# A change to a kernel

A Trainium2 kernel in raw Bass. Each change is traced through the code before it is run; then its result is given, and at the end why.

## The inputs

From the reference program:

~~~python
D_MODEL = 2048
BATCH = 1
SEQ = 512
DEPTH = 1
CTX_LEN = 256
GRID_W = 64
EPS = 1e-6
MIX_W = D_MODEL
HY_W = D_MODEL // 4
MLA_HEADS = 8
MLA_DN = 128
MLA_DR = 64
MLA_DV = 128
MLA_W = MLA_HEADS * MLA_DV
Q_RANK = D_MODEL // 4
KV_RANK = D_MODEL // 8
POOL_W = D_MODEL // 4
POOL_WINDOWS = (2, 4, 8, 16)
N_POOL_GROUPS = len(POOL_WINDOWS)
POOL_GROUP = POOL_W // N_POOL_GROUPS
SHORT_CONV = 3
FILTER_EMB = 33
FILTER_BANDS = (FILTER_EMB - 1) // 2
FILTER_HIDDEN = 64
DECAY_TARGET = 1e-2
FAST_DECAY = 0.3
SLOW_DECAY = 1.5
ROPE_BASE = 10000.0
Q_BLOCK = 128
ATTN_SCALE = (MLA_DN + MLA_DR) ** -0.5
OFF_HY = 0
OFF_HY_G = OFF_HY + 3 * HY_W
OFF_Q = OFF_HY_G + HY_W
OFF_KV = OFF_Q + Q_RANK
OFF_KR = OFF_KV + KV_RANK
OFF_MLA_G = OFF_KR + MLA_DR
OFF_POOL = OFF_MLA_G + MLA_W
OFF_POOL_G = OFF_POOL + POOL_W
N_IN = OFF_POOL_G + POOL_W
kernel_name = "hybrid_hyena_mla_pool_prefix_dit"
~~~

The reference program's inputs, by name, type and shape:

~~~text
x: float32 [1, 512, 2048]
c: float32 [1, 2048]
ctx: float32 [1, 256, 2048]
c_ctx: float32 [2048]
norm_g: float32 [1, 2048]
w_ada: float32 [1, 2048, 6144]
b_ada: float32 [1, 6144]
w_in: float32 [1, 2048, 4928]
hy_conv_w: float32 [1, 3, 1536]
hy_conv_b: float32 [1, 1536]
hf_w1: float32 [1, 33, 64]
hf_b1: float32 [1, 64]
hf_freq: float32 [1, 64]
hf_w2: float32 [1, 64, 64]
hf_b2: float32 [1, 64]
hf_w3: float32 [1, 64, 2048]
hy_bias: float32 [1, 2, 512]
q_norm_g: float32 [1, 512]
w_uq: float32 [1, 512, 1536]
kv_norm_g: float32 [1, 256]
w_ukv: float32 [1, 256, 2048]
w_pool: float32 [1, 4, 128, 128]
pool_scale: float32 [1, 512]
w_out: float32 [1, 2048, 2048]
final_norm_g: float32 [2048]
~~~

## The kernel

This version passes the check below. Parts that the changes do not touch are left out, as marked.

~~~python
import math
from contextlib import ExitStack
import numpy as np
import concourse.bass as bass
from concourse import mybir
F32 = mybir.dt.float32
F32R = mybir.dt.float32r
ALU = mybir.AluOpType
ACT = mybir.ActivationFunctionType
AX = mybir.AxisListType
P = 128
D = 2048
KT = D // P
L = 512
LC = 256
LK = L + LC
EPS = 1e-6
HEADS, DN, DR, DV = 8, 128, 64, 128
SCALE = (DN + DR) ** -0.5
HF = L // 2
P_BSH, P_BSC, P_NG = 0, 16, 32
P_CW, P_CB, P_HB, P_QG, P_KG, P_PS = 48, 84, 96, 104, 108, 110
# ... lines 23 to 25 left out
U_COLS = U_KV + 3 * LK
A_TILES = 5
B_GROUPS = 17
# ... lines 29 to 43 stand in the diff
SIDES = (1, 7, 6, 4, 2, 5, 3)
# ... lines 45 to 57 left out
def backbone(nc, mem, t, out):
    U, UG, at = mem["U"], mem["UG"], mem["at"]
    ident, ones, eps = mem["ident"], mem["ones"], mem["eps"]
    with ExitStack() as ctx:
# ... lines 62 to 68 left out
        mod, scale_bias = alloc("mod", 4 * KT), alloc("scale_bias", KT)
        nrm, small, shift_cols = alloc("nrm", 8), alloc("hy_small", 8), alloc("shift_cols", 8)
        psum = ctx.enter_context(nc.psum_tensor("pp", [P, 8, 512], F32))
        ps = [psum[:, i, :] for i in range(8)]
        AW = A_TILES * P
        FREE = 43.75
        h_hi, h_lo = at("h_hi", FREE, KT * L, F32R), at("h_lo", FREE + 16, KT * L, F32R)
        wb_hi = at("w_hi", FREE + 32, 2 * 1024, F32R)
        wb_raw, wb_lo = at("w_raw", FREE + 36, KW * 1024), at("w_lo", FREE + 36, KW * 1024, F32R)
        TAB, TMP = FREE + 42, FREE + 54
        c_in_place, tmp, rstd, rstd_c = at("c_raw", TAB, KT * LC), at("h_tmp", TAB + 8, 2 * LK), at("rstd", TAB + 11, L), at("rstd_c", TMP, LC)
        a_hi, a_lo = at("a_hi", FREE + 14, 2 * L, F32R), at("a_lo", FREE + 30, 2 * L, F32R)
        spread = at("silu_spread", FREE + 13, 32 * KT)
        shift_x, shift_c = at("shift_x", TMP + 0.5, AW), at("shift_c", TMP + 1.75, 3 * P)
# ... lines 83 to 89 stand in the diff
        inv_hi, inv_raw, inv_lo = at("inv_hi", TAB + 3, L, F32R), at("inv_raw", TAB + 7, L), at("inv_lo", TAB + 7, L, F32R)
        by_time = [at(f"y_by_time{x}", p, L) for x, p in enumerate((TAB + 8, TAB + 10))]
        last_hi, last_raw, last_lo = at("last_hi", 42.75, 256, F32R), at("last_raw", 43.25, 256), at("last_lo", 43.25, 256, F32R)
        T = at("temps", TMP, 5 * L)
# ... lines 94 to 96 left out
        steps_ = at("filter_steps", FREE, 4 * L)
# ... lines 98 to 127 left out
        out_tmp, ss, rs = at("out_tmp", TAB + 16, L), at("row_sums", 24.5, 16), at("row_scale", 24.625, 12)
# ... lines 129 to 131 left out
        gain = UG[:, 4 * L:12 * L].rearrange("p (k f c) -> p k f c", f=2, c=256)[:, :, 1, :]
# ... lines 133 to 141 left out
            return t["w_out"][4 * (2 * half + b) + ((1, 2)[c] if side else (0, 3)[c]), :, :]
# ... lines 143 to 153 stand in the diff
            return T[:, i * L:(i + 1) * L]
        def u(i):
            return U[:, i * L:(i + 1) * L]
        def ug(i):
            return UG[:, i * L:(i + 1) * L]
        def conv_raw(i):
            return ug(4 + i % 4) if i < 8 else (u(12), u(6), u(7), u(12))[i - 8]
# ... lines 161 to 224 left out
        x_in = [sem(f"x_in{i}") for i in range(4)]
        ident_in, cond_in, const = sem("ident_in"), sem("cond_in"), sem("const")
        ada_in = [sem(f"ada_in{s}") for s in range(3)]
        wa_in = [sem(f"wa_in{s}") for s in range(2)]
        wb_in = [sem(f"wb_in{s}") for s in range(KW)]
        gate_in = [sem(f"gate_in{s}") for s in range(2)]
        silu_done = sem("silu_done")
        sq_done, sum_done = sem("sq_done"), sem("sum_done")
        c_in = [sem(f"c_in{i}") for i in range(2)]
        csq, csum_done, row_sums, a_scaled = sem("ctx_sq"), sem("ctx_sum"), sem("weight_row_sums"), sem("a_scaled")
        a_hi_done, a_lo_done = sem("a_hi_done"), sem("a_lo_done")
        root_done = sem("root_done")
        ada_mm, rows_done, comb_mm = sem("ada_mm"), sem("rows_done"), sem("comb_mm")
        mod_done, mod_scale, first_x_in, scaled = sem("mod_done"), sem("mod_scale"), sem("first_x_in"), sem("scaled")
        h_hi_done, h_lo_done = sem("h_hi_done"), sem("h_lo_done")
        wa_hi_done, wa_lo_done = sem("wa_hi_done"), sem("wa_lo_done")
        mmA_done, evA_done = sem("mmA_done"), sem("evA_done")
# ... lines 242 to 256 left out
        by_time_done = sem("by_time_done")
# ... lines 258 to 263 stand in the diff
        nrm_done, nrm_hi, nrm_lo = sem("nrm_done_a"), sem("nrm_hi"), sem("nrm_lo")
# ... lines 265 to 283 left out
        def x_there(eng, k):
            if k == 0:
                eng.wait_ge(first_x_in, 16)
            else:
                eng.wait_ge(x_in[k // 2 % 4], 16 * (k // 8) + 16)
# ... lines 289 to 297 left out
        def _(eng):
            eng.dma_start(first_in[:], t["first"]).then_inc(cond_in, 16)
# ... lines 300 to 307 stand in the diff
                eng.dma_start(c_in_place[:, p * L:(p + 1) * L], t["cT"][:, p * L:(p + 1) * L]).then_inc(c_in[p % 2], 16)
            def load_ada(b):
                if b >= 3:
                    eng.wait_ge(ada_mm, b - 2)
                dst, src = (ada[b % 3][:, 0:2048], t["w_scale"][b]) if b < EARLY else (ada[b % 3][:], t["w_ada"][b - EARLY])
                eng.dma_start(dst, src).then_inc(ada_in[b % 3], 16)
            def load_wa(j):
                if j >= 2:
# ... lines 316 to 334 stand in the diff
                if j in X_STEPS:
# ... lines 336 to 348 left out
            def load_decay(e):
# ... lines 350 to 364 stand in the diff
                slot = n - 2
# ... lines 366 to 395 left out
                if slot == 46:
                    eng.wait_ge(evA_done, 8)
# ... lines 398 to 403 left out
                if slot == 63:
                    eng.wait_ge(pool_done, 4)
                    eng.dma_start(gate_rows_[:], t["b_gate"].to_broadcast([P, D])).then_inc(gate_in[0], 16)
            def load(p, part, signal):
# ... lines 408 to 441 left out
            for n in range(4, 28):
# ... lines 443 to 448 left out
                if n == 9:
                    eng.wait_ge(side_made, 4)
                    eng.wait_ge(mix_lo, 8)
                    eng.dma_start(gain, t["gain"].to_broadcast([P, D]).rearrange("p (k c) -> p k c", c=256)).then_inc(gain_in, 16)
            for i, tok in enumerate(LAST_TOKENS):
# ... lines 454 to 461 left out
                else:
# ... lines 463 to 467 left out
                    eng.dma_start(out[rows, 1536:D], y_block(tok, 3)).then_inc(stored, 16)
            eng.wait_ge(stored, 208)
        @block.gpsimd
        def _(eng):
# ... lines 472 to 490 left out
            for j in range(KT):
# ... lines 492 to 497 left out
                eng.tensor_tensor(hi[:, AW - DR:AW], raw[:, 4 * P:AW - DR], hi[:, 4 * P:AW - DR], ALU.subtract).then_inc(wa_lo_done, 1)
# ... lines 499 to 514 left out
            for i, x in enumerate((prob(0), q_square(0))):
# ... lines 516 to 522 stand in the diff
            def first_side(c):
# ... lines 524 to 528 left out
            for g in range(4):
# ... lines 530 to 546 left out
                eng.wait_ge(pool_done, g + 1)
# ... lines 548 to 554 stand in the diff
                        eng.wait_ge(s_mm, n)
# ... lines 556 to 602 left out
        def _(eng):
            eng.dma_start(feats, t["feats"]).then_inc(feat_in, 16)
            eng.dma_start(mem["ident"][:], t["ident"]).then_inc(ident_in, 16)
            def first_tokens(j):
# ... lines 607 to 610 left out
                eng.wait_ge(mod_scale, j + 1)
                eng.activation(a_hi[:, s * L:(s + 1) * L], x_tile(j), ACT.Copy, scale=mod[:, 4 * j + 2:4 * j + 3]).then_inc(a_hi_done, 1)
                c_there(eng, j)
                eng.activation(lane(c_hi, s, LC, LC), c_tile(j), ACT.Copy, scale=mod[:, 4 * j + 3:4 * j + 4]).then_inc(a_hi_done, 1)
            def token_square(k):
# ... lines 616 to 619 left out
                eng.activation(tmp[:, s * LK:s * LK + L], x_tile(k), ACT.Square).then_inc(sq_done, 1)
            def context_square(k):
                c_there(eng, k)
                if k >= 2:
                    eng.wait_ge(csum_done, k - 1)
                s = k % 2
                eng.activation(tmp[:, s * LK + L:(s + 1) * LK], c_tile(k), ACT.Square).then_inc(csq, 1)
            def token_root(r):
                eng.wait_ge(sum_mm, r + 1)
                eng.activation(tmp[:, r * LC:(r + 1) * LC], ps[7][:, 256:512], ACT.Sqrt, bias=eps[:, 0:1], scale=1.0 / D).then_inc(root_done, 1)
            def tokens(k):
# ... lines 631 to 639 stand in the diff
                eng.activation(rows[:, a:256], ps[7][:, a:256], ACT.Copy).then_inc(rows_done, 1)
            def shift_of(k, at_column):
# ... lines 642 to 648 stand in the diff
                               scale=par[:, P_NG + j:P_NG + j + 1]).then_inc(mod_scale, 1)
                if j >= EARLY:
                    shift_of(j, 0)
            def late_shifts():
                eng.wait_ge(comb_mm, LATE + 1)
                for k in range(EARLY):
                    shift_of(k, 2 * k)
            def rows_of_w(j):
                eng.wait_ge(wa_in[j % 2], 16 * (j // 2) + 16)
                if j >= 2:
                    eng.wait_ge(mmA_done, j - 1)
                eng.activation(lane(wa_hi, j % 2, AW - DR, AW), wa_raw(j)[:, 0:AW - DR], ACT.Copy).then_inc(wa_hi_done, 1)
            eng.wait_ge(cond_in, 16)
            eng.activation(silu_c[:], cond, ACT.Silu).then_inc(silu_done, 1)
            eng.wait_ge(silu_done, 1)
            eng.wait_ge(const, 3)
            eng.activation(spread[:].rearrange("p (k r) -> p k r", r=32)[:, :, 0:2],
                           silu_c[:].rearrange("p (k r) -> p k r", r=2), ACT.Copy).then_inc(silu_done, 1)
# ... lines 667 to 669 left out
            eng.activation(nrm[:, 0:1], eps[:, 0:1], ACT.Sin)
            rows_out(0)
            rows_of_w(0)
            eng.wait_ge(const, 4)
            modulation(0)
# ... lines 675 to 681 stand in the diff
                first_tokens(j + 1)
                if j == 1:
                    sine(1)
                    eng.activation(nrm[:, 0:1], eps[:, 0:1], ACT.Sqrt)
# ... lines 686 to 698 left out
                    token_square(2 * p + 1)
# ... lines 700 to 708 stand in the diff
                eng.wait_ge(wb_in[n % KW], 16 * (n // KW) + 16)
# ... lines 710 to 712 left out
            def convolved(i, bank, signal, count):
                eng.activation(conv_raw(i), bank, ACT.Copy).then_inc(signal, 1)
                eng.wait_ge(signal, count)
                centre(i)
# ... lines 717 to 722 stand in the diff
                eng.activation(U[:, U_KV + i * LK + L:U_KV + (i + 1) * LK],
                               ps[5 + i // 2][:, (i % 2) * LC:(i % 2 + 1) * LC], ACT.Copy).then_inc(evA_done, 1)
            def context_shift(i):
                eng.wait_ge(a_scaled, 3 + i)
                x = U[:, U_KV + i * LK:U_KV + (i + 1) * LK]
                eng.activation(x[:, 0:L], x[:, 0:L], ACT.Identity, bias=shift_cols[:, 2 + i:3 + i], scale=1.0)
                eng.activation(x[:, L:LK], x[:, L:LK], ACT.Identity, bias=shift_cols[:, 5 + i:6 + i], scale=1.0).then_inc(evA_done, 1)
            def evacuate(e):
                bank = ps[e % 2][:]
                eng.wait_ge(tile_mm, e + 1)
                if e < 6 or 10 <= e < 14:
# ... lines 734 to 743 left out
                    if e == 13:
                        eng.activation(conv_raw(i), bank, ACT.Copy).then_inc(ev_done, 1)
# ... lines 746 to 758 left out
            def last_centre():
                eng.wait_ge(conv_done, 11)
                eng.wait_ge(ev_done, 14)
                eng.activation(conv_out(11), conv_raw(11), ACT.Identity, bias=par[:, P_CB + 11:P_CB + 12],
                               scale=par[:, P_CW + 23:P_CW + 24]).then_inc(centre_done, 1)
            def hidden_high():
                eng.wait_ge(mlp_sin, 2)
                eng.activation(h2[0:64, :], sines[1], ACT.Copy).then_inc(mlp_sin, 1)
# ... lines 767 to 798 left out
            def biased(n):
                o = n // 2
                eng.wait_ge(tr_done, 2 * n + 2)
                for c in (2 * (n % 2), 2 * (n % 2) + 1):
                    eng.activation(u(c), u(c), ACT.Copy, scale=par[:, P_HB + 4 * o + c:P_HB + 4 * o + c + 1]).then_inc(bias_done, 1)
# ... lines 804 to 813 left out
            def context_squares():
                eng.wait_ge(y_done, 12)
                eng.wait_ge(evA_done, 8)
# ... lines 817 to 823 stand in the diff
                eng.wait_ge(nrm_done, 2)
                eng.wait_ge(kr_done, 1)
                for i in range(4):
# ... lines 827 to 833 stand in the diff
                eng.wait_ge(kr_done, 2)
                eng.activation(kr_hi[:], k_rope, ACT.Copy).then_inc(kr_cut, 1)
                for i in range(2):
                    eng.activation(kv_hi[:, i * LK:(i + 1) * LK], kv_t(i), ACT.Copy).then_inc(nrm_hi, 1)
# ... lines 838 to 878 left out
            def exp(n):
# ... lines 880 to 883 left out
                eng.activation(prob(n % 3).rearrange("p (a b) -> p a b", a=2), psum[:, 2 * (n % 2):2 * (n % 2) + 2, 0:384], ACT.Exp,
                               bias=st[:, 4 * s + 1:4 * s + 2], scale=SCALE, accum_out=st[:, 4 * s + 2:4 * s + 3]).then_inc(e_done, 1)
# ... lines 886 to 925 left out
            def hold(u, b):
                eng.wait_ge(wo_mm, chunk_of(u, b, 1) + 1)
                for i, x in enumerate((product1 if u == 1 else product7)[b]):
                    eng.activation(x[:], ps[BANKS[u][b] + i][:], ACT.Copy, scale=-1.0).then_inc(held, 1)
            def row_squares(tok, b):
# ... lines 931 to 934 left out
                eng.activation(out_tmp[:], y_block(tok, b), ACT.Square, accum_out=ss[:, 4 * tok + b:4 * tok + b + 1]).then_inc(osq_done, 1)
            def last_root(i):
# ... lines 937 to 939 left out
                eng.activation(rs[:, 3 * tok + 1:3 * tok + 2], ss[:, 4 * tok + 3:4 * tok + 4], ACT.Sqrt, bias=rs[:, 3 * tok:3 * tok + 1],
                               scale=1.0 / D).then_inc(root_done, 1)
            def last_scale(i):
# ... lines 943 to 945 left out
                for b in range(2):
# ... lines 947 to 977 stand in the diff
# ... lines 978 to 982 left out
                if n == 3:
# ... lines 984 to 989 stand in the diff
# ... lines 990 to 1012 left out
                for o in range(2):
# ... lines 1014 to 1018 left out
                    if f == 5:
                        eng.wait_ge(norm_mm, o + 1)
                        eng.activation(small[:, 0:4], ps[7][:, 0:4], ACT.Sqrt, bias=eps[:, 0:1], scale=0.5).then_inc(norm_root, 1)
                    for half, c in ((0, n - TC[o]), (1, n - TC[o] - 4)):
# ... lines 1023 to 1026 left out
                        if c == 1:
# ... lines 1028 to 1033 stand in the diff
                    evacuate(2 * (n // 4))
# ... lines 1035 to 1151 left out
        def _(eng):
# ... lines 1153 to 1157 left out
            eng.memset(ones[:], 1.0).then_inc(const, 1)
            eng.memset(eps[:], EPS).then_inc(const, 1)
# ... lines 1160 to 1163 left out
            def first_tokens(j):
                s = j % 2
                m = mod[:, 4 * j:4 * j + 4]
                eng.wait_ge(a_hi_done, 2 * j + 1)
                eng.scalar_tensor_tensor(out=a_lo[:, s * L:(s + 1) * L], in0=x_tile(j), scalar=m[:, 2:3], in1=a_hi[:, s * L:(s + 1) * L],
                                         op0=ALU.mult, op1=ALU.subtract).then_inc(a_lo_done, 1)
            def first_context(j):
                s = j % 2
                m = mod[:, 4 * j:4 * j + 4]
                eng.wait_ge(a_hi_done, 2 * j + 2)
# ... lines 1174 to 1181 stand in the diff
                    eng.memset(shift_c[:, 3 * P - DR:3 * P], 0.0)
                for dst, x, sh in ((shift_x[:, 0:AW - DR], w[:, 0:AW - DR], mod[:, 4 * j:4 * j + 1]),
                                   (shift_c[:, 0:3 * P - DR], w[:, 2 * P:AW - DR], mod[:, 4 * j + 1:4 * j + 2])):
                    if j == EARLY:
                        ins = eng.tensor_scalar(dst, x, sh, None, ALU.mult)
                    else:
                        eng.wait_ge(row_sums, shifts_of(j) - 1)
                        ins = eng.scalar_tensor_tensor(out=dst, in0=x, scalar=sh, in1=dst, op0=ALU.mult, op1=ALU.add)
                ins.then_inc(row_sums, 1)
            def square_sum(k):
                s = k % 2
                eng.wait_ge(sq_done, k + 1)
                if k == 0:
                    eng.tensor_copy(rstd[:], tmp[:, 0:L]).then_inc(sum_done, 1)
                else:
                    eng.wait_ge(sum_done, k)
                    eng.tensor_tensor(rstd[:], rstd[:], tmp[:, s * LK:s * LK + L], ALU.add).then_inc(sum_done, 1)
            def first_context_sum(k):
                s = k % 2
                eng.wait_ge(csq, k + 1)
                if k == 0:
                    eng.tensor_copy(rstd_c[:], tmp[:, L:LK]).then_inc(csum_done, 1)
                else:
                    eng.wait_ge(csum_done, k)
                    eng.tensor_tensor(rstd_c[:], rstd_c[:], tmp[:, s * LK + L:(s + 1) * LK], ALU.add).then_inc(csum_done, 1)
            def token_reciprocal(r):
# ... lines 1208 to 1229 stand in the diff
                x = U[:, U_KV + i * LK:U_KV + (i + 1) * LK]
                eng.tensor_tensor(x[:, 0:L], x[:, 0:L], rstd[:], ALU.mult)
                eng.tensor_tensor(x[:, L:LK], x[:, L:LK], tmp[:, L:LK], ALU.mult).then_inc(a_scaled, 1)
            def hidden(layer):
                a = arg
                eng.wait_ge(mlp_mm, layer + 1)
                bias = hf[0:64, 128:129] if layer == 0 else hf[0:64, 130:131]
                eng.tensor_scalar(a, ps[6][0:64, :], bias, hf[0:64, 129:130], ALU.add, ALU.mult).then_inc(mlp_arg, 1)
# ... lines 1238 to 1250 left out
            for j in range(KT - 1):
# ... lines 1252 to 1271 left out
                if j >= 12:
                    tokens(2 * j - 24)
                    tokens(2 * j - 23)
# ... lines 1275 to 1283 stand in the diff
            def gate_rows(k):
# ... lines 1285 to 1293 left out
            def gate_rows_done():
                eng.wait_ge(comb_mm, KT + 2)
# ... lines 1296 to 1300 left out
            def neighbour_taps(i):
                src, dst = conv_raw(i), conv_out(i)
                eng.wait_ge(centre_done, i + 1)
                link(eng.scalar_tensor_tensor(out=dst[:, 1:L], in0=src[:, 0:L - 1], scalar=par[:, P_CW + i:P_CW + i + 1],
                                              in1=dst[:, 1:L], op0=ALU.mult, op1=ALU.add))
                eng.scalar_tensor_tensor(out=dst[:, 0:L - 1], in0=src[:, 1:L], scalar=par[:, P_CW + 24 + i:P_CW + 25 + i],
                                         in1=dst[:, 0:L - 1], op0=ALU.mult, op1=ALU.add).then_inc(conv_done, 1)
# ... lines 1308 to 1368 left out
            def butterflies(n):
# ... lines 1370 to 1372 left out
                to = T[:, 0:4 * L].rearrange("p (m x f c) -> p m f x c", m=2, x=2, f=2)
# ... lines 1374 to 1425 left out
            def context_reciprocal(part):
                eng.wait_ge(root_done, 5)
# ... lines 1428 to 1433 left out
            def key_cosine():
                eng.wait_ge(rope_in, 32 + 64)
                eng.wait_ge(evA_done, 8)
# ... lines 1437 to 1461 left out
            def context_low():
                for i in range(2):
                    eng.wait_ge(nrm_hi, i + 1)
                    eng.tensor_tensor(kv_lo[:, i * LK:(i + 1) * LK], kv_t(i), kv_hi[:, i * LK:(i + 1) * LK], ALU.subtract).then_inc(nrm_lo, 1)
# ... lines 1466 to 1584 left out
            def row_mean(i):
# ... lines 1586 to 1589 left out
                eng.tensor_scalar(r, r, 1.0 / D, EPS, ALU.mult, ALU.add).then_inc(row_sum, 1)
            def last_blocks(i):
                tok = LAST_TOKENS[i]
                r = rs[:, 3 * tok:3 * tok + 3]
                eng.wait_ge(root_done, i + 7)
# ... lines 1595 to 1610 left out
            for n in range(4 * B_GROUPS):
# ... lines 1612 to 1623 left out
                if n == 0:
                    tokens(8)
                    tokens(9)
                    scale(10)
                    scale(11)
                    tokens(10)
                    tokens(11)
                    scale(12)
                    scale(13)
                if n == 1:
                    tokens(12)
                    tokens(13)
                    scale(14)
                    scale(15)
# ... lines 1638 to 1645 stand in the diff
                    fixed_low(2)
# ... lines 1647 to 1650 left out
                    eng.tensor_tensor(h2[64:128, :], sines[1], h2[0:64, :], ALU.subtract).then_inc(mlp_sin, 1)
# ... lines 1652 to 1658 stand in the diff
                    if 0 <= f < 4:
# ... lines 1660 to 1682 left out
                if n == 8:
# ... lines 1684 to 1690 stand in the diff
                if n in (36, 37, 38):
# ... lines 1692 to 1716 left out
                if n in (59, 60):
                    eng.wait_ge(root_done, 6)
# ... lines 1719 to 1862 left out
        def _(eng):
            def at_work(n):
                for _ in range(n):
# ... lines 1866 to 1874 stand in the diff
                    if b == 0 and kk == 8:
                        at_work(1)
                        eng.wait_ge(hf_in, 16)
                    strip = kk % 4
                    mm = eng.matmul(ps[7][32 * strip:32 * strip + 32, 256 - n:256], spread[:, 32 * kk:32 * kk + 32],
                                    ada[b % 3][:, kk * n:(kk + 1) * n], start=kk < 4, stop=kk >= KT - 4,
                                    tile_position=(0, 32 * strip))
                mm.then_inc(ada_mm, 1)
            def combine(b):
                eng.wait_ge(rows_done, b + 1)
                if b >= EARLY:
                    eng.matmul(ps[7][:, 0:2], rows[:, 0:P], comb[:], start=True, stop=True)
                eng.matmul(ps[7][:, 2:4], rows[:, P:2 * P], comb[:], start=True, stop=True).then_inc(comb_mm, 1)
# ... lines 1888 to 1907 left out
                return mm
# ... lines 1909 to 1922 stand in the diff
                    eng.wait_ge(feat_in, 16)
# ... lines 1924 to 1930 left out
            eng.wait_ge(silu_done, 2)
            ada_vectors(0)
# ... lines 1933 to 1935 left out
            for j in range(KT):
# ... lines 1937 to 1944 left out
                for i in range(A_TILES):
# ... lines 1946 to 1950 left out
                    if j == 0 and i == 1:
                        combine(1)
                        hidden(1)
# ... lines 1954 to 1973 stand in the diff
                hh, hl = h_hi[:, kk * L:(kk + 1) * L], h_lo[:, kk * L:(kk + 1) * L]
# ... lines 1975 to 1979 left out
            def half_chunk(n, part):
# ... lines 1981 to 1985 left out
                if c == 0:
                    if g:
                        eng.wait_ge(ev_done, 2 * g - 1 + part)
                    else:
                        eng.wait_ge(evA_done, 1 + part)
# ... lines 1991 to 2005 left out
            def taps(o, l):
# ... lines 2007 to 2013 left out
                else:
                    eng.wait_ge(evA_done, 5)
                    eng.wait_ge(root_done, 4)
# ... lines 2017 to 2044 left out
            def gate_sums():
# ... lines 2046 to 2050 left out
                mm.then_inc(comb_mm, 1)
# ... lines 2052 to 2106 left out
            def unturned(n):
                eng.wait_ge(by_time_done, 2 * n + 2)
                eng.wait_ge(f_done, 4 * (n // 2) + 4)
                for c in range(2):
                    for times in range(4):
                        a = times % 2 * 256 + c * P
                        mm = eng.transpose(ps[2 + 2 * (n % 2) + c][:, times * P:(times + 1) * P], by_time[times // 2][:, a:a + P], ident[:])
# ... lines 2114 to 2119 stand in the diff
                        taps(o, f)
# ... lines 2121 to 2136 left out
                if n == 44:
                    eng.wait_ge(nsum_done, 3)
                    for x in (sum_hi, sum_lo):
                        eng.matmul(ps[4][:], ones[:].bitcast(F32R), x[:, 0:L], start=x is sum_hi, stop=x is not sum_hi)
                        mm = eng.matmul(ps[5][:, 0:LC], ones[:].bitcast(F32R), x[:, L:LK], start=x is sum_hi, stop=x is not sum_hi)
                    mm.then_inc(sum_mm, 1)
                if n == 57:
                    eng.wait_ge(nsum_done, 6)
                    for x in (sum_hi, sum_lo):
# ... lines 2146 to 2151 stand in the diff
            def both(hi, lo, a, n, rows=slice(None)):
# ... lines 2153 to 2342 left out
        def at(name, tile, cols, dt=F32):
            return nc.alloc_sbuf_tensor_at(name, [P, cols], dt, offset=base + int(tile * 2048))
        mem["at"], mem["UG"], mem["U"] = at, alloc("UG", KT * L), alloc("U", U_COLS)
        backbone(nc, mem, t, out)
def layout(inputs):
# ... lines 2348 to 2351 left out
    par = np.concatenate([
        cols(b_ada[:D], 16), cols(b_ada[D:2 * D], 16), cols(f["norm_g"][0], 16),
        cols(f["hy_conv_w"][0], 36), cols(f["hy_conv_b"][0], 12), cols(f["hy_bias"][0], 8),
        cols(f["q_norm_g"][0], 4), cols(f["kv_norm_g"][0], 2), cols(f["pool_scale"][0], 4)], axis=1)
# ... lines 2356 to 2358 left out
    k_rope = w_in[:, o_kr:o_kr + DR]
    first = [tile(0), tile(P), tile(o_kv), tile(o_kv + P), k_rope]
    rest = ([tile(i * P) for i in range(2, 8)] + [tile(o_mg + i * P) for i in range(4)]
# ... lines 2362 to 2372 stand in the diff
    fours = np.concatenate([np.arange(0, HF, 2), np.arange(1, HF, 2)])
    waves = [fn(np.outer(2 * np.arange(HF) + odd, w))[:, mirror] for fn in (np.cos, np.sin) for odd in (0, 1)]
    rows = [m[mirror if i % 2 else fours] for i, m in enumerate(waves)]
    tables = np.concatenate([m[i * P:(i + 1) * P, 0:256 if odd else P] for odd, m in zip((0, 1, 0, 1), rows) for i in range(2)]
                            + [m.T[0:P][:, fours] for m in waves[::2]]
                            + [m[1::2, 0:P] for m in waves[1::2]], axis=1)
    f32 = np.float32
    order = np.concatenate([2 * fours, 2 * mirror + 1])
# ... lines 2381 to 2398 left out
        at = np.concatenate([np.arange(8), np.arange(L - 8, L)])
# ... lines 2400 to 2440 left out
~~~

## The check

Each version is built for the chip and then run in the instruction-level simulator with its race detector on. The run must end, and the outputs must be finite and agree with the reference within bounds. A version can fail by a data race, a semaphore race, a deadlock, NaN or inf, wrong values, a read of memory that it has not written, or a refusal by the build. The simulator fills memory that was never written with NaN and refuses most reads of bytes that still belong to an earlier tile. The race detector takes semaphore waits and drains, with what follows from them, as order. Queue order serves between TensorE's matmuls and transposes, except in the row-tile case below; on another engine it does not order a compute instruction's write after an earlier compute instruction's read, whatever the distance. It also counts as data races, when nothing orders them, two engines on one PSUM bank and 32-partition quadrant, reads included; two matmuls from different row tiles of one tiling mode into one bank and quadrant; and two Pool instructions in which different Q7 cores both read or both write the same 16 partitions, the cores being counted from each operand's start partition. A wait on an engine's compute instruction covers its earlier compute instructions. Most reads of SBUF or PSUM bytes last written under another tensor's name are refused, padding included.

## Change 1, to the kernel above

~~~diff
--- before.py
+++ after.py
@@ -29,15 +29,17 @@
 CH = 4
 KW = 3
 TF, TC = (4, 20), (9, 25)
-NEIGHBOURS = (2, 2, 8, 8, 10, 10, 18, 19, 26, 26, 30, 34)
+NEIGHBOURS = (5, 6, 8, 8, 10, 10, 18, 19, 26, 26, 30, 34)
 GATES = 39
 INVERSE, UNTURNED = (6, 9), (7, 10)
 X_STEPS = (0, 2, 4, 5, 7, 8, 9, 10)
-EARLY, LATE = 2, 13
-def block_of(k):
-    return k + (k >= LATE)
+EARLY, LATE = 2, KT
 def shifts_of(k):
-    return (k + 1 if k >= LATE else LATE - 1 + k if k < EARLY else k - 1)
+    return (KT - 1 + k if k < EARLY else k - 1)
+def place_of(k):
+    return (k - EARLY) % KT
+def block_at(p):
+    return (p + EARLY) % KT
 CHUNKS = [(1, 0, 0), (1, 1, 0), (1, 0, 1), (1, 1, 1)] + [(u, b, c) for u, b in (
     (7, 0), (6, 0), (4, 0), (2, 0), (2, 1), (7, 1), (6, 1), (4, 1), (5, 0), (5, 1), (3, 0), (3, 1)) for c in range(2)]
 BANKS = {1: (0, 2), 2: (0, 2), 7: (4, 0), 4: (4, 0), 6: (6, 2), 5: (6, 2), 3: (6, 2)}
@@ -83,7 +85,6 @@
         rows = at("mod_rows", TMP + 2.5, 256)
         ada = [at(f"ada_raw{s}", p, 4096) for s, p in enumerate((16, 24, FREE + 32))]
         wa_raw_ = at("wa_raw", 32, 2 * AW)
-        wa_first = at("wa_first", FREE + 25, EARLY * AW)
         c_hi, c_lo = at("hc_hi", 34.5, 2 * LC, F32R), at("hc_lo", 35.5, 2 * LC, F32R)
         wa_hi, wa_lo = at("wa_hi", 36.5, 2 * AW, F32R), at("wa_lo", 39, 2 * AW, F32R)
         fwd_hi, fwd_raw, fwd_lo = at("fwd_hi", TAB, 1536, F32R), at("fwd_raw", TAB + 4, 1536), at("fwd_lo", TAB + 4, 1536, F32R)
@@ -143,11 +144,11 @@
         def w_sum(u, b, c):
             return w_sums[4 * SUMS.index(u) + 2 * b + c, :, :]
         def x_tile(k):
-            return UG[:, bass.ts(k, L)]
+            return UG[:, bass.ts(place_of(k), L)]
         def c_tile(k):
             return c_in_place[:, bass.ts(k, LC)]
         def wa_raw(j):
-            return (wa_first if j < EARLY else wa_raw_)[:, (j % 2) * AW:(j % 2 + 1) * AW]
+            return wa_raw_[:, (j % 2) * AW:(j % 2 + 1) * AW]
         def lane(x, s, n=1024, pitch=1024):
             return x[:, s * pitch:s * pitch + n]
         def tmp_of(i):
@@ -258,6 +259,7 @@
         i_mm, bias_done, y_done = sem("i_mm"), sem("bias_done"), sem("y_done")
         step, pool_step = sem("dve_step_p"), sem("pool_step_p")
         rope_in, wq_in, wk_in, wv_in = x_in[1], x_in[3], first_x_in, sem("value_w_in")
+        shifted_in = silu_done
         nsq_done, nsum_done, sum_mm = sem("norm_sq_done"), sem("norm_sum_done"), sem("norm_sum_mm")
         swap_in, gate_cut = sem("swap_in"), sem("gate_cut")
         kr_done, kr_cut = sem("kr_done"), sem("kr_cut")
@@ -300,8 +302,9 @@
             def load_x(p):
                 if p >= 4:
                     eng.wait_ge(sq_done, 2 * p - 6)
-                a = p * 1024 if p else L
-                eng.dma_start(UG[:, a:(p + 1) * 1024], t["xT"][:, a:(p + 1) * 1024]).then_inc(x_in[p % 4], 16)
+                a, n = (2 * p, 2) if p else (1, 1)
+                to = place_of(a) * L
+                eng.dma_start(UG[:, to:to + n * L], t["xT"][:, a * L:(a + n) * L]).then_inc(x_in[p % 4], 16)
             def load_c(p):
                 if p >= 2:
                     eng.wait_ge(csq, 2 * p - 2)
@@ -316,19 +319,17 @@
                     eng.wait_ge(wa_lo_done, j - 1)
                 if j >= EARLY + 2:
                     eng.wait_ge(row_sums, shifts_of(j - 2))
-                eng.dma_start(wa_raw(j)[:, 0:AW - DR], t["wa"][j, :, :]).then_inc(wa_in[j % 2], 16)
+                eng.dma_start(wa_raw(j)[:, 0:AW - DR], t["wa"][j % KT, :, :]).then_inc(wa_in[j % 2], 16)
             eng.dma_start(ada[0][:, 0:1024], t["w_scale"][0, :, 0:1024]).then_inc(ada_in[0], 16)
             eng.dma_start(ada[0][:, 1024:2048], t["w_scale"][0, :, 1024:2048]).then_inc(hf_in, 16)
             load_wa(0)
-            eng.dma_start(UG[:, 0:L], t["xT"][:, 0:L]).then_inc(first_x_in, 16)
+            eng.dma_start(x_tile(0), t["xT"][:, 0:L]).then_inc(first_x_in, 16)
             load_c(0)
             load_ada(1)
             load_x(0)
             load_wa(1)
             for j in range(2, KT):
-                if j == LATE:
-                    load_ada(LATE)
-                load_ada(block_of(j))
+                load_ada(j)
                 if j % 2 == 0:
                     load_c(j // 2)
                 load_wa(j)
@@ -350,15 +351,18 @@
                 eng.dma_start(decay(e), t["decay"][e % 5, :, :]).then_inc(dec_in[e % 2], 16)
             def load_w3(o):
                 eng.dma_start(w3_raw[:], t["w3"][o, :, :]).then_inc(w3_in, 16)
+            load_ada(LATE)
             eng.wait_ge(ada_mm, KT - 1)
             for n in range(KW):
                 load_b(n)
             load_decay(0)
             load_decay(1)
+            load_wa(KT)
             eng.wait_ge(scaled, 4)
             load_w3(0)
             eng.wait_ge(a_lo_done, 2 * KT)
             eng.wait_ge(csum_done, KT)
+            load_wa(KT + 1)
             eng.dma_start(fwd_raw[:], t["tables"][:, 0:1536]).then_inc(tab_in, 16)
             for n in range(KW, 4 * B_GROUPS):
                 load_b(n)
@@ -516,7 +520,7 @@
                 hi = sum_hi[:, 0:L if i else LK]
                 eng.wait_ge(nsum_done, 3 * i + 1)
                 if i:
-                    eng.wait_ge(sum_mm, 4)
+                    eng.wait_ge(sum_mm, 5)
                 eng.tensor_copy(hi, x).then_inc(nsum_done, 1)
                 eng.wait_ge(nsum_done, 3 * i + 2)
                 eng.tensor_tensor(sum_lo[:, 0:L if i else LK], x, hi, ALU.subtract).then_inc(nsum_done, 1)
@@ -548,7 +552,7 @@
                 if g in SUM_POOLS:
                     sum_transfer(len(SUM_SLOTS) + SUM_POOLS.index(g))
             chunk_done(eng, 65)
-            eng.wait_ge(sum_mm, 5)
+            eng.wait_ge(sum_mm, 6)
             for g in (1, 2, 3, 0):
                 if g == 0:
                     for i, n in enumerate(SUM_STEPS):
@@ -631,9 +635,9 @@
                 if k >= KT - 2:
                     eng.wait_ge(mmA_done, KT + 2)
                 eng.wait_ge(scaled, k + 1)
-                s = k % 2
+                s, j = k % 2, block_at(k)
                 eng.activation(h_hi[:, bass.ts(k, L)], tmp[:, s * LK:s * LK + L], ACT.Identity,
-                               bias=mod[:, 4 * k:4 * k + 1], scale=1.0).then_inc(h_hi_done, 1)
+                               bias=mod[:, 4 * j:4 * j + 1], scale=1.0).then_inc(h_hi_done, 1)
             def rows_out(b):
                 eng.wait_ge(ada_mm, b + 1)
                 a = P if b < EARLY else 0
@@ -642,7 +646,7 @@
                 eng.activation(mod[:, 4 * k:4 * k + 2], ps[7][:, at_column:at_column + 2], ACT.Identity,
                                bias=par[:, P_BSH + k:P_BSH + k + 1], scale=1.0).then_inc(mod_done, 1)
             def modulation(j):
-                eng.wait_ge(comb_mm, block_of(j) + 1)
+                eng.wait_ge(comb_mm, j + 1)
                 if j in (11, 12):
                     eng.wait_ge(sum_mm, j - 10)
                 eng.activation(mod[:, 4 * j + 2:4 * j + 4], ps[7][:, 2:4], ACT.Identity, bias=scale_bias[:, j:j + 1],
@@ -675,7 +679,7 @@
             first_tokens(0)
             sine(0)
             for j in range(KT - 1):
-                rows_out(block_of(j + 1))
+                rows_out(j + 1)
                 if j == 0:
                     rows_of_w(1)
                 modulation(j + 1)
@@ -700,9 +704,6 @@
                 if j >= 12:
                     tokens(2 * j - 24)
                     tokens(2 * j - 23)
-                if j + 2 == LATE:
-                    rows_out(LATE)
-                    late_shifts()
                 if j + 2 < KT:
                     rows_of_w(j + 2)
             def chunk_high(n):
@@ -717,6 +718,17 @@
             def centre(i):
                 eng.activation(conv_out(i), conv_raw(i), ACT.Identity, bias=par[:, P_CB + i:P_CB + i + 1],
                                scale=par[:, P_CW + 12 + i:P_CW + 13 + i]).then_inc(centre_done, 1)
+            def shift_columns():
+                eng.wait_ge(sum_mm, 4)
+                eng.activation(shift_cols[:], ps[7][:, 256:264], ACT.Copy).then_inc(root_done, 1)
+            def first_shifts():
+                eng.wait_ge(root_done, 4)
+                eng.wait_ge(evA_done, 5)
+                for i in range(2):
+                    eng.activation(conv_raw(i), conv_raw(i), ACT.Identity, bias=shift_cols[:, i:i + 1], scale=1.0).then_inc(shifted_in, 1)
+                for i in range(2):
+                    eng.wait_ge(shifted_in, 3 + i)
+                    centre(i)
             def context(i):
                 eng.wait_ge(mmA_done, KT + 2)
                 eng.activation(U[:, U_KV + i * LK:U_KV + i * LK + L], ps[2 + i][:], ACT.Copy)
@@ -817,7 +829,7 @@
                 for i in range(2):
                     eng.activation(prob(i), kv_t(i), ACT.Square).then_inc(nsq_done, 1)
             def context_root():
-                eng.wait_ge(sum_mm, 4)
+                eng.wait_ge(sum_mm, 5)
                 eng.activation(prob(1)[:, 0:L], ps[4][:], ACT.Sqrt, bias=eps[:, 0:1], scale=1.0 / 256)
                 eng.activation(prob(1)[:, L:LK], ps[5][:, 0:LC], ACT.Sqrt, bias=eps[:, 0:1], scale=1.0 / 256).then_inc(root_done, 1)
             def query_squares():
@@ -827,7 +839,7 @@
                     eng.wait_ge(ev_done, 23 + i)
                     eng.activation(q_square(i), q_t(i), ACT.Square).then_inc(nsq_done, 1)
             def query_root():
-                eng.wait_ge(sum_mm, 5)
+                eng.wait_ge(sum_mm, 6)
                 eng.activation(tb, ps[4][:], ACT.Sqrt, bias=eps[:, 0:1], scale=1.0 / 512).then_inc(root_done, 1)
             def context_high():
                 eng.wait_ge(comb_mm, KT + 2)
@@ -947,31 +959,29 @@
                     eng.activation(y_block(tok, b), y_block(tok, b), ACT.Copy, scale=rs[:, 3 * tok + 2:3 * tok + 3]).then_inc(fin_act, 1)
             chunk_high(0)
             eng.wait_ge(sum_mm, 3)
-            eng.activation(shift_cols[:], ps[7][:, 256:264], ACT.Copy).then_inc(root_done, 1)
+            eng.activation(tmp[:, L:LK], ps[7][:, 0:256], ACT.Sqrt, bias=eps[:, 0:1], scale=1.0 / D).then_inc(root_done, 1)
             tokens(6)
             tokens(7)
-            eng.wait_ge(root_done, 3)
             for i in range(2):
                 eng.wait_ge(a_scaled, i + 1)
-                eng.activation(conv_raw(i), ps[i][:], ACT.Identity, bias=shift_cols[:, i:i + 1], scale=1.0).then_inc(evA_done, 1)
+                eng.activation(conv_raw(i), ps[i][:], ACT.Copy).then_inc(evA_done, 1)
             for n in range(4 * B_GROUPS):
                 if n and n % 4 == 0:
                     evacuate(2 * (n // 4) - 1)
                 if n + 1 < 4 * B_GROUPS:
                     chunk_high(n + 1)
                 if n == 0:
-                    eng.activation(tmp[:, L:LK], ps[7][:, 0:256], ACT.Sqrt, bias=eps[:, 0:1], scale=1.0 / D).then_inc(root_done, 1)
-                    for k in range(8, 12):
-                        tokens(k)
+                    tokens(8)
+                    tokens(9)
+                    rows_out(LATE)
+                    hidden_high()
+                    tokens(10)
+                    tokens(11)
                 if n == 1:
                     tokens(12)
                     tokens(13)
-                    eng.wait_ge(evA_done, 2)
-                    for i in range(2):
-                        centre(i)
-                if n == 0:
-                    hidden_high()
                 if n == 2:
+                    late_shifts()
                     tokens(14)
                     tokens(15)
                     filter_weights(0)
@@ -984,6 +994,8 @@
                     eng.wait_ge(tab_in, 32)
                     eng.activation(last_hi[:], last_raw[:], ACT.Copy)
                     eng.activation(fwd_hi[:], fwd_raw[:], ACT.Copy).then_inc(fixed_hi, 1)
+                if n == 3:
+                    shift_columns()
                 if n in (TF[0] + 3, TF[1] + 3):
                     evacuate(2 * (n // 4))
                 if n == TF[1] - 2:
@@ -1028,6 +1040,8 @@
                             odd_parts(m)
                         if c == 4:
                             product_high(m)
+                if n == 4:
+                    first_shifts()
                 if n in (37, 38, 39):
                     context_shift(n - 37)
                 if n % 4 == 3 and n not in (TF[0] + 3, TF[1] + 3):
@@ -1174,8 +1188,8 @@
                 eng.scalar_tensor_tensor(out=lane(c_lo, s, LC, LC), in0=c_tile(j), scalar=m[:, 3:4], in1=lane(c_hi, s, LC, LC),
                                          op0=ALU.mult, op1=ALU.subtract).then_inc(a_lo_done, 1)
             def shifted(j):
-                w = wa_raw(j)
-                eng.wait_ge(wa_in[j % 2], 16 * (j // 2) + 16)
+                w, load = wa_raw(j), j + KT if j < EARLY else j
+                eng.wait_ge(wa_in[j % 2], 16 * (load // 2) + 16)
                 eng.wait_ge(mod_done, shifts_of(j))
                 if j == EARLY:
                     eng.memset(shift_x[:, AW - DR:AW], 0.0)
@@ -1208,22 +1222,22 @@
                 eng.wait_ge(root_done, r + 1)
                 link(eng.reciprocal(rstd[:, r * LC:(r + 1) * LC], tmp[:, r * LC:(r + 1) * LC]))
             def scale(k):
-                s = k % 2
+                s, j = k % 2, block_at(k)
                 if k >= 2:
                     eng.wait_ge(h_lo_done, k - 1)
-                eng.scalar_tensor_tensor(out=tmp[:, s * LK:s * LK + L], in0=x_tile(k), scalar=mod[:, 4 * k + 2:4 * k + 3],
+                eng.scalar_tensor_tensor(out=tmp[:, s * LK:s * LK + L], in0=x_tile(j), scalar=mod[:, 4 * j + 2:4 * j + 3],
                                          in1=rstd[:], op0=ALU.mult, op1=ALU.mult).then_inc(scaled, 1)
             def tokens(k):
-                s = k % 2
+                s, j = k % 2, block_at(k)
                 eng.wait_ge(scaled, k + 1)
                 eng.wait_ge(h_hi_done, k + 1)
-                eng.scalar_tensor_tensor(out=h_lo[:, bass.ts(k, L)], in0=tmp[:, s * LK:s * LK + L], scalar=mod[:, 4 * k:4 * k + 1],
+                eng.scalar_tensor_tensor(out=h_lo[:, bass.ts(k, L)], in0=tmp[:, s * LK:s * LK + L], scalar=mod[:, 4 * j:4 * j + 1],
                                          in1=h_hi[:, bass.ts(k, L)], op0=ALU.add, op1=ALU.subtract).then_inc(h_lo_done, 1)
             def normed(i):
                 eng.wait_ge(mmA_done, KT + i)
                 eng.tensor_tensor(ps[i][:], ps[i][:], rstd[:], ALU.mult).then_inc(a_scaled, 1)
             def context_factor():
-                eng.wait_ge(root_done, 4)
+                eng.wait_ge(root_done, 3)
                 link(eng.reciprocal(tmp[:, L:LK], tmp[:, L:LK]))
             def context_normed(i):
                 eng.wait_ge(evA_done, 3 + i)
@@ -1275,9 +1289,6 @@
                 if j >= 11:
                     scale(2 * j - 22)
                     scale(2 * j - 21)
-                if j + 2 == LATE:
-                    for k in range(EARLY):
-                        shifted(k)
             def chunk_low(n):
                 eng.wait_ge(wb_hi_done, n + 1)
                 eng.tensor_tensor(lane(wb_lo, n % KW), lane(wb_raw, n % KW), lane(wb_hi, n % 2), ALU.subtract).then_inc(wb_lo_done, 1)
@@ -1638,8 +1649,8 @@
                 if n == 2:
                     tokens(14)
                     tokens(15)
-                    for i in range(2):
-                        neighbour_taps(i)
+                    for k in range(EARLY):
+                        shifted(k)
                 if n == 3:
                     fixed_low(0)
                 if n == 13:
@@ -1652,7 +1663,7 @@
                 if n == 3:
                     fixed_low(1)
                 for i in range(12):
-                    if NEIGHBOURS[i] == n and n not in (2, 8, 18, 30, 34):
+                    if NEIGHBOURS[i] == n and n not in (5, 6, 8, 18, 30, 34):
                         neighbour_taps(i)
                 for o in range(2):
                     f = n - TF[o]
@@ -1684,7 +1695,7 @@
                     neighbour_taps(2)
                     neighbour_taps(3)
                 for i in range(12):
-                    if NEIGHBOURS[i] == n and n in (18, 30, 34):
+                    if NEIGHBOURS[i] == n and n in (5, 6, 18, 30, 34):
                         neighbour_taps(i)
                 if n == 35:
                     context_factor()
@@ -1866,9 +1877,11 @@
                     eng.matmul(ps[5][:, 0:P], ones[:], ones[:], start=True, stop=True)
             def ada_vectors(b):
                 if b:
-                    eng.wait_ge(mod_scale, b - (b > LATE))
+                    eng.wait_ge(mod_scale, b)
                 if b > EARLY:
-                    eng.wait_ge(mod_done, b - EARLY + (EARLY - 1) * (b > LATE))
+                    eng.wait_ge(mod_done, b - EARLY)
+                if b == LATE:
+                    eng.wait_ge(root_done, 3)
                 eng.wait_ge(ada_in[b % 3], 16 * (b // 3) + 16)
                 n = P if b < EARLY else 256
                 for kk in range(KT):
@@ -1909,14 +1922,16 @@
             def square_sums(r):
                 eng.wait_ge(sum_done, KT)
                 eng.matmul(ps[7][:, 256:512], ones[:], rstd[:, r * LC:(r + 1) * LC], start=True, stop=True).then_inc(sum_mm, 1)
+            def context_square_sums():
+                eng.wait_ge(csum_done, KT)
+                eng.wait_ge(root_done, 2)
+                eng.matmul(ps[7][:, 0:256], ones[:], rstd_c[:], start=True, stop=True).then_inc(sum_mm, 1)
             def shift_columns():
                 eng.wait_ge(row_sums, KT)
-                eng.wait_ge(csum_done, KT)
-                eng.wait_ge(root_done, 2)
                 for i in range(8):
                     w = shift_x[:, i * P:(i + 1) * P] if i < 5 else shift_c[:, (i - 5) * P:(i - 4) * P]
-                    eng.matmul(ps[7][:, 256 + i:257 + i], w, ones[:, 0:1], start=True, stop=True)
-                eng.matmul(ps[7][:, 0:256], ones[:], rstd_c[:], start=True, stop=True).then_inc(sum_mm, 1)
+                    mm = eng.matmul(ps[7][:, 256 + i:257 + i], w, ones[:, 0:1], start=True, stop=True)
+                mm.then_inc(sum_mm, 1)
             def hidden(layer):
                 if layer == 0:
                     eng.wait_ge(cond_in, 16)
@@ -1954,20 +1969,15 @@
                     if i == 0 and j + 1 < KT:
                         if j in (11, 12):
                             eng.wait_ge(root_done, j - 10)
-                        ada_vectors(block_of(j + 1))
-                    if j + 2 == LATE and i == 3:
-                        eng.wait_ge(root_done, 2)
-                        ada_vectors(LATE)
+                        ada_vectors(j + 1)
                     if i == 1 and 0 < j < KT - 1:
-                        combine(block_of(j + 1))
-                    if j + 2 == LATE and i == 4:
-                        combine(LATE)
+                        combine(j + 1)
                     if i == 1 and j in (10, 11):
                         square_sums(j - 10)
                     if j == KT - 1 and i < 2:
                         mm.then_inc(mmA_done, 1)
                         if i == 1:
-                            shift_columns()
+                            context_square_sums()
                 mm.then_inc(mmA_done, 1)
             def products(n, k, i):
                 kk = (n % CH) * CH + k
@@ -2114,6 +2124,8 @@
                     mm.then_inc(i_mm, 1)
             for n in range(4 * B_GROUPS):
                 half_chunk(n, 0)
+                if n == 0:
+                    ada_vectors(LATE)
                 for o in range(2):
                     f = n - TF[o]
                     if 0 <= f < 4:
@@ -2146,6 +2158,10 @@
                         mm = eng.matmul(ps[4][:], ones[:].bitcast(F32R), x[:, 0:L], start=x is sum_hi, stop=x is not sum_hi)
                     mm.then_inc(sum_mm, 1)
                 half_chunk(n, 1)
+                if n == 1:
+                    combine(LATE)
+                if n == 3:
+                    shift_columns()
                 for o in range(2):
                     if n - TC[o] == INVERSE[1]:
                         inverse(2 * o + 1)
@@ -2362,11 +2378,12 @@
             + [tile(i * P) for i in range(8, 12)] + [tile(o_hg + i * P) for i in range(4)]
             + [tile(o_mg + i * P) for i in range(4, 8)] + [tile(o_q + i * P) for i in range(4)]
             + [tile(o_pool + i * P) for i in range(4)] + [tile(o_pg + i * P) for i in range(4)])
+    rest = [np.roll(x, -EARLY * P, axis=0) for x in rest]
     wa = np.concatenate(first, axis=1).reshape(KT, P, A_TILES * P - DR)
     wb = np.concatenate(rest, axis=1).reshape(CH, CH, P, B_GROUPS, 256).transpose(3, 0, 2, 1, 4)
     ss = np.stack([w_ada[:, :D].reshape(KT, P, KT, P), w_ada[:, D:2 * D].reshape(KT, P, KT, P)], axis=3)
     late = np.stack([w_ada[:, :P].reshape(KT, P, P), w_ada[:, P:2 * P].reshape(KT, P, P)], axis=2)[:, :, None]
-    blocks = np.concatenate([ss[:, :, EARLY:LATE], late, ss[:, :, LATE:]], axis=2)
+    blocks = np.concatenate([ss[:, :, EARLY:], late], axis=2)
     gate = w_ada[:, 2 * D:]
     w = np.pi * (2 * np.arange(HF) + 1) / (2.0 * L)
     mirror = np.concatenate([np.arange(0, HF, 2), np.arange(HF - 1, 0, -2)])
~~~

### Trace

1. Hunks in order.
   - `NEIGHBOURS` becomes 5, 6 for the first two; `LATE` becomes 16; `place_of`/`block_at` are new.
   - `wa_first` goes, and `wa_raw` always uses `wa_raw_`. `x_tile` is rotated in UG.
   - `shifted_in` aliases `silu_done`.
   - Loads: `load_x` rotated, `load_wa(16)` and `load_wa(17)` added, `load_ada(16)` moved last.
   - `sum_mm` thresholds 4 and 5 become 5 and 6.
   - `tokens`/`scale` index `mod` by `block_at(k)`.
   - `late_shifts` moves from the first phase to ScalarE step n == 2, directly before `tokens(14)`.
   - `shift_columns` and `first_shifts` are new on ScalarE; `shifted(0)` and `shifted(1)` move to VectorE n == 2.
   - TensorE: `ada_vectors(16)` at n == 0, `combine(16)` after n == 1, `shift_columns` after n == 3.
   - Host layout: `rest` rolled by 256 rows, and the late ada block placed last.

2. Does the rotation agree between host and kernel? `x_tile(2)` is UG slot 0 and `x_tile(0)` is slot 14. `scale(k)` reads `x_tile(block_at(k))`, which is UG slot k as before. h slot 0 holds block 2, slot 13 block 15, slots 14 and 15 blocks 0 and 1. `np.roll(x, -256, axis=0)` puts rows of block 2 first in `wb`. `wa` is unrolled and is used with original j. `load_x(7)` has a = 14, place 12, two blocks, and `load_x(0)` puts block 1 at slot 15. The values agree.

3. Are the reloads of `wa` counted correctly? Slot 0 takes loads 0, 2, ..., 14 for a count of 128, then load 16 for 144. `shifted(0)` waits 16*(16//2)+16 = 144; `shifted(1)` uses load 17, also 144 on slot 1. Load 16 waits `wa_lo_done` 15 and `row_sums` `shifts_of(14)` = 13; load 17 waits 16 and 14. These cover the last readers of j = 14 and 15. `shifts_of(0)` = 15 and `shifts_of(1)` = 16, so `row_sums` reaches 16 with the last shift, as TensorE expects.

4. Do the counters meet? `sum_mm`: two token sums, context sums 3, shift columns 4, n == 44 gives 5, n == 57 gives 6. `root_done`: 1, 2, context square root 3, shift copy 4, then 5 and 6. The changed waits match. `comb_mm` reaches 17 at `combine(16)`, and `LATE + 1` = 17. `silu_done` is 2 before the alias adds 3 and 4, and all its waits for 1 or 2 are long past.

5. Can the new order deadlock? ScalarE n == 0 waits `ada_mm` 17; TensorE issues it after `half_chunk(0, 0)`, needing `root_done` 3, `mod_scale` 16 and `mod_done` 14, all earlier on ScalarE. `late_shifts` at n == 2 needs `combine(16)`, after chunk 1. Chunk 3 needs h slots 14 and 15, which follow. `shift_columns` on TensorE after n == 3 needs `row_sums` 16 from VectorE n == 2. The taps from n == 4 need `evA_done` 5 and `root_done` 4, both reached with ScalarE n == 3. No cycle shows.

6. Does something overwrite `spread` before `ada_vectors(16)` reads it? `spread` starts at 43.75 + 13 = 56.75 tiles and is one tile long, exactly h_hi slot 13. `tokens(13)` is at n == 1, after `rows_out(LATE)` waited `ada_mm` 17. That wait closes the overlap. Block 16 uses ada slot 1 (tiles 24 to 32), and its load waits `ada_mm` 14, which covers block 13, its prior reader. The mapping of the filter scratch in U is left out.

7. PSUM bank 7: context sums land in columns 0 to 255. ScalarE reads them and raises `root_done` to 3, for which `ada_vectors(LATE)` waits. `combine` waits `rows_done` 17. `late_shifts` reads columns 0 to 3; the next printed TensorE write to the bank is `shift_columns`, behind `row_sums` 16, which VectorE raises only after `mod_done` 16. ScalarE then copies 256:264 after `sum_mm` 4. The bank is ordered across engines.

8. Is the shift of blocks 2 to 15 visible to ScalarE `tokens`? `ada_vectors(16)` waits `mod_done` 14, and ScalarE `rows_out(LATE)` waits `ada_mm` 17, so by `tokens(12)` all of those are covered. Earlier blocks are covered by the chain through earlier `ada_vectors(b)`, each waiting `mod_done` b-2, and the ScalarE waits on `ada_mm`.

9. Is the shift of blocks 0 and 1 visible to ScalarE `tokens(14)` and `tokens(15)`? The issue order at n == 2 is:
   - `shift_of(0, 0)` writes `mod[:, 0:2]`, `mod_done` 15;
   - `shift_of(1, 2)` writes `mod[:, 4:6]`, `mod_done` 16;
   - `tokens(14)`, j = `block_at(14)` = 0, reads `mod[:, 0:1]` as bias;
   - `tokens(15)`, j = 1, reads `mod[:, 4:5]`.

   The waits in `tokens` are `mmA_done` 18 and `scaled` 15 or 16. The first is met by first-phase TensorE work. `scaled` 15 and 16 come from VectorE `scale(14)` and `scale(15)` at n == 1, which never wait for `mod_done` 15. `chunk_high(3)` stands before `late_shifts`. No ScalarE wait between write and read follows from either shift.

10. Did the former placement carry such an order? Formerly `late_shifts` came at j = 11, and `ada_vectors(14)` waited `mod_done` 14 - 2 + 1 = 13, while ScalarE later waited `comb_mm` for block 14 before `tokens(0)`. That chain covered both shifts. With block 16 last, no later ada block supplies it.

11. Could queue order close it? The Trainium skill's VectorE page says a same-engine read-after-write is not safe without a semaphore, and reports a small ScalarE result read stale when the next operation uses it as a pointer operand; it also says one intervening operation removed staleness in the VectorE measurement. Here one activation stands between each pair, but the check takes only waits and drains as order outside TensorE. The kernel itself waits for its own engine: `eng.wait_ge(silu_done, 1)` before `spread`, and `eng.wait_ge(root_done, 4)` before `shift_cols`. The suspicion remains open.

12. VectorE reads of the same columns are different: `shifted` waits `mod_done` 15 and 16, and its `tokens(14)` waits `h_hi_done` 15, an instruction after both shifts. `first_shifts` waits `root_done` 4 and `evA_done` 5, then 3 and 4 before `centre`. Those close.

13. Forecast: the counters, rotation and bank 7 hold. The one fault found is the unordered ScalarE write of `mod` columns 0 and 4 and the bias reads in `tokens(14)` and `tokens(15)`, met on every schedule. A data race report should come first; the residual doubt is whether the detector accepts that read at a distance of one instruction.

Verdict before the run: it fails with a data race (chance of passing: 23 in 100).

### Result

The version failed with a data race.

~~~text
RaceCondition: Single-core race (core 0)
READ(mod) without proper synchronization with prior op WRITE(mod) which is Activation instruction #160, but this READ is only synchronized with Activation instructions through #158.
Prior Instruction I-1379 : ACT Activation wait:S[comb_mm]>=17 out=[dt.float32@mod_set:[[64, 128], [1, 2]]] in=[dt.float32@pp_set+3584:[[4096, 128], [1, 2]], dt.float32@first_in_set+163:[[279, 128], [1, 1]], 1, 0] func=ActivationFunctionType.Identity  update:S[mod_done]++1
Current Instruction I-1383 : ACT Activation wait:S[scaled]>=15 out=[dt.float32r@h_hi_49_set+7168:[[8192, 128], [1, 512]]] in=[dt.float32@h_tmp_55_set:[[1536, 128], [1, 512]], dt.float32@mod_set:[[64, 128], [1, 1]], 1, 0] func=ActivationFunctionType.Identity  update:S[h_hi_done]++1
~~~

## Trying a fix

Step 9 found this. I-1379 is `shift_of(0, 0)`, Activation #160: its input offset 3584 is 7*512. I-1383 is `tokens(14)`: output offset 7168 is 14*512. ScalarE is synchronized only through #158. One wait for `mod_done` 16 also covers `tokens(15)`.

~~~diff
--- before.py
+++ after.py
@@ -983,4 +983,5 @@
                 if n == 2:
                     late_shifts()
+                    eng.wait_ge(mod_done, KT)
                     tokens(14)
                     tokens(15)
~~~

Fourteen earlier shifts and these two bring `mod_done` to exactly 16, so the wait ends after both writes and orders both bias reads. It waits only for instructions already issued on ScalarE, so no cycle arises. No space or count changes. The remaining risk is a second fault hidden by this one, in left-out users of the `wa_raw`, `ada` or `shift_x` bytes, which now live longer. That doubt is moderate. Chance of passing: 77 in 100.

The patched version passed the check.

The run confirms that the wait for `mod_done` at `KT` (16) removes the race and that the moved loads and late shifts pass together; it was not run on a chip. The patch cures the fault. It orders slightly more than `tokens(14)` needs: that call also waits for `shift_of(1, 2)`, whose columns it does not read. A wait inside ScalarE's `tokens`, for `shifts_of(block_at(k))`, would ask each reader for its own shift.

## Why change 1 failed

The deciding rule is the check's: outside TensorE, only semaphore waits and drains, with what follows from them, order a read after an earlier write on the same engine.

In the kernel before the change, `ada_vectors(14)` waited for `mod_done` 13, both late shifts included, and `rows_out(14)` then waited for `ada_mm` 15 before `tokens(0)`.

Harm on a chip is unclear. The VectorE page of the Trainium skill reports stale small operands on back-to-back instructions, a ScalarE accumulator output among them, and says that one intervening VectorE operation removed it. Here one ScalarE activation intervenes, and this kernel was not run on a chip.

The trace in hindsight. The forecast was right, and by the real cause. Step 9 decided it, with step 10 on the lost chain and step 11 on the rule. Recounted: `shifts_of(0)` = 15, `shifts_of(1)` = 16, `place_of(0)` = 14, old `mod_done` threshold 14 - 2 + 1 = 13. The message settles the doubt in step 13: one instruction of distance does not count as order. It names only the `tokens(14)` pair; the `tokens(15)` pair of step 9 is likely the same fault, and the patched version's one wait covers it too. That version's pass also supports, in the simulator, the rotation, deadlock and bank 7 findings of steps 2, 5 and 7. Step 6 left the filter scratch open, and step 5 passed over left-out lines; no fault showed there in the run.

To carry over. When a producer is moved and its reader is on the same engine, TensorE aside, find which semaphore waits or drains used to order the read after the write, and check that a wait or drain, directly or through another engine, still does so.
